# A change to a kernel

A Trainium2 kernel in raw Bass. Each change is traced through the code before it is run; then its result is given, and at the end why.

## The inputs

From the reference program:

~~~python
D_MODEL = 1024
BATCH = 1
SEQ = 512
DEPTH = 1
N_HEADS = 8
N_KV_HEADS = 2
HEAD_DIM = 64
WINDOW = 128
BLOCK = 128
ATTN_Q = N_HEADS * HEAD_DIM
ATTN_KV = N_KV_HEADS * HEAD_DIM
N_BUCKETS = 32
MAX_EXACT = N_BUCKETS // 2
MAX_DISTANCE = 128
GM_WIDTH = 512
GM_GROUPS = 4
GM_GROUP_DIM = GM_WIDTH // GM_GROUPS
GM_CHUNK = 128
IN_WIDTH = ATTN_Q + 2 * ATTN_KV + 2 * GM_WIDTH + 2 * D_MODEL
N_GROUPS = 4
EXPERTS_PER_GROUP = 8
N_EXPERTS = N_GROUPS * EXPERTS_PER_GROUP
TOP_K = 2
D_EXPERT = 512
MOE_BLOCK = 128
EPS = 1e-6
NEG = -1e30
CONV_C = 1024
CONV_W = 31
FOX_HEADS = 16
FOX_HD = 64
FOX_W = FOX_HEADS * FOX_HD
Q_BLOCK = 128
IN_SPLITS = (CONV_C, CONV_C, FOX_W, FOX_W, FOX_W, FOX_HEADS, D_MODEL, D_MODEL)
IN_COLS = sum(IN_SPLITS)
PEER_HEADS = 8
PEER_NKEYS = 128
PEER_EXPERTS = PEER_NKEYS * PEER_NKEYS
PEER_DK = 256
PEER_TOPK = 16
PEER_CHUNK = 128
NEG_2 = -1e30
_drawn_inputs = setup_inputs
def setup_inputs(seed=0):
    out = dict(first_inputs(seed))
    for name, value in second_inputs(seed + 1).items():
        if name != "x":
            out[name + "_2"] = value
    return out
def setup_inputs(seed=0):
    import zlib
    import numpy as np
    out = dict(_drawn_inputs(seed))
    spreads = {}
    factors = {'sinks': 6.549,
     'gm_ln_g': 2.735,
     'b_router_g': 3.079,
     'norm1_g_2': 2.982,
     'conv_ln_g_2': 12.907,
     'conv_ln_b_2': 13.942,
     'normf_g_2': 8.083,
     'gm_ln_b': 3.104,
     'conv_b_2': 5.723,
     'norm2_g_2': 4.976}
    for name, (base, spread) in spreads.items():
        noise = np.random.default_rng([zlib.crc32(name.encode()), seed]).standard_normal(out[name].shape)
        drawn = base * np.exp(spread * noise) if base else spread * noise
        out[name] = jnp.asarray(drawn.astype(out[name].dtype))
    for name, factor in factors.items():
        out[name] = (out[name] * factor).astype(out[name].dtype)
    return out
~~~

## The kernel

This version passes the check below. Parts that the changes do not touch are left out, as marked.

~~~python
import math
from collections import deque
from contextlib import ExitStack, contextmanager
import numpy as np
import concourse.bass as bass
from concourse import mybir
F32 = mybir.dt.float32
F32R = mybir.dt.float32r
BF16 = mybir.dt.bfloat16
U32 = mybir.dt.uint32
I32 = mybir.dt.int32
ALU = mybir.AluOpType
# ... lines 13 to 16 left out
NT = 4
KC = 8
NEG = -1e30
EPS = 1e-6
N_EXP = 32
N_OVER = 7
N_BLK = N_EXP + N_OVER
TD = 128
TDN = T - TD
# ... lines 26 to 31 stand in the diff
def bucket_thresholds():
    n = np.arange(0, 129)
    nf = np.maximum(n, 1).astype(np.float32)
    large = 16 + (np.log(nf / np.float32(16)) / np.float32(math.log(8.0)) * np.float32(16)).astype(np.int32)
    b = np.where(n < 16, n, np.minimum(large, 31))
    return [int(np.argmax(b >= k)) for k in range(32)]
GROUPS = (("w_in", 16), ("p_a", 2), ("p_b", 2), ("w_o", 4), ("moe", 6 * N_EXP), ("w_in2", 28), ("w_fo", 4),
# ... lines 39 to 63 left out
def places(name, first=0, n=None):
    n = dict(GROUPS)[name] - first if n is None else n
    return list(range(FIRST[name] + first, FIRST[name] + first + n))
# ... lines 67 to 71 left out
    ring, last, slots, before, fresh = deque(range(RING + MORE)), {}, [], [], {}
# ... lines 73 to 202 left out
    def wait_ge(self, what, *event):
        if self.box.known or (what, *event) in self.box.at:
            self.reached(*self.box.at[(what, *event)])
# ... lines 206 to 210 left out
    def inc(self, ins, what, *event):
        ins.then_inc(self.box.sem(what), 1)
        self.mine.append(self.note(what, 1, event))
        if self.depth and len(self.mine) >= self.depth:
            self.reached(*self.mine[-self.depth])
# ... lines 216 to 225 left out
    def dma(self, ins, what, *event):
        ins.then_inc(self.box.sem(what), 16)
        self.note(what, 16, event)
class Plan:
    def __init__(self, nc, ctx, I, out):
        self.nc, self.I, self.out = nc, I, out
        n = [0]
        def sb(stack, name, shape, dt=F32):
            n[0] += 1
            return stack.enter_context(nc.sbuf_tensor(f"{name}_{n[0]}", shape, dt))
        self.PS = ctx.enter_context(nc.psum_tensor("PS", [128, 8, 512], F32))
        self.raw = [sb(ctx, f"raw{i}", [128, 4, 512]) for i in range(RING)]
        self.whi = [sb(ctx, f"whi{i}", [128, 4, 512], F32R) for i in range(HRING)]
        self.wlo = [sb(ctx, f"wlo{i}", [128, 4, 512], F32R) for i in range(HRING)]
        self.XT = sb(ctx, "XT", [128, KC, T])
        with ExitStack() as st:
            self.HH = sb(st, "HH", [128, KC, T], F32R)
            self.HL = sb(st, "HL", [128, KC, T], F32R)
        self.raw += [sb(ctx, f"raw{RING + i}", [128, 4, 512]) for i in range(MORE)]
        self.ident = sb(ctx, "ident", [128, 128])
# ... lines 246 to 251 left out
        self.rstd = sb(ctx, "rstd", [128, T])
        self.sq = sb(ctx, "sq", [128, 2, T])
        self.ht = sb(ctx, "ht", [128, 2, T])
        self.hf = sb(ctx, "hf", [128, 2, T])
        self.sg1 = sb(ctx, "sg1", [128, 8])
        self.sg2 = sb(ctx, "sg2", [128, 8])
        self.TB = sb(ctx, "TB", [128, N_BLK, 4], U32)
        over = sb(ctx, "over", [128, N_OVER * 6 + 1], U32)
# ... lines 260 to 266 stand in the diff
        self.cd = dram("c_scratch", (2, 16, T))
        self.spilled = {k: dram(f"{k}_scratch", (128, 8, T)) for k in ("ga", "gb", "q", "k")}
        self.vd = dram("v_scratch", (4, 128, 512))
        self.XD = dram("x5_dram", (T, D))
        self.GD = dram("gates_dram", (TDN // 16, 128, 2048))
        self.SD = dram("acts_dram", (64, 128, 2 * TDN))
        with ExitStack() as st:
            acc = sb(st, "acc", [128, 2, 512])
            self.qT = sb(st, "qT", [128, 4, T])
            self.kT = sb(st, "kT", [128, T])
            self.vN = sb(st, "vN", [128, 4, 128])
# ... lines 278 to 284 stand in the diff
                self.prow = sb(s2, "prow", [128, 640])
                self.prowt = sb(s2, "prowt", [128, 640])
                self.mask = sb(s2, "mask", [128, 2, 16, 128], BF16)
                acc2 = sb(s2, "acc2", [128, 2, 512])
                self.dl = sb(s2, "dl", [128, 3, 8])
                self.dlb = sb(s2, "dlb", [128, 3, 8], BF16)
                self.dbd = sb(s2, "dbd", [128, 3, 4, 8], BF16)
# ... lines 292 to 309 left out
            self.bt = [t[:, :, :].rearrange("p a (b s) -> p (a b) s", b=2) for t in (self.sq, self.ht)]
# ... lines 311 to 318 left out
        with ExitStack() as st:
# ... lines 320 to 323 left out
            for name, shape in (("lgt", (4, 36)), ("gm", (4,)), ("key", (4, 4)), ("io4", (4,)), ("oh4", (4, 4)),
# ... lines 325 to 331 left out
                                ("blk", (8, N_BLK)), ("put", (8, 3, N_BLK)), ("vals", (2, 4, 3)), ("tf", (2, N_BLK))):
# ... lines 333 to 336 left out
        with ExitStack() as st:
# ... lines 338 to 345 left out
            self.io512, self.put = sb(st, "io512", [128, T]), sb(st, "put", [128, T], F32R)
# ... lines 347 to 418 left out
        self.EQF = bass.AP(self.cand, 0, [[1024, 128], [16, 64], [1, 16]])
# ... lines 420 to 423 left out
def mm3(t, dst, wh, wl, xh, xl, first, last, w_moves=False):
    ins = None
    for n, (w, x) in enumerate(((wh, xh), (wh, xl), (wl, xh))):
        a, b = (x, w) if w_moves else (w, x)
        ins = t.matmul(dst, a, b, start=(first and n == 0), stop=(last and n == 2))
    return ins
# ... lines 430 to 432 left out
def pe_project(pe, m, name, ps, form, hi, lo, inputs, empty, tick=None):
    t = pe.e
    for g, p in enumerate(ps):
        h = pe_unit(pe, p)
        for j in range(4):
            if g == 0:
                pe.wait_ge(*empty[j])
            for c in range(4):
# ... lines 441 to 443 left out
                s = slice(128 * j, 128 * j + 128)
                if form == "T":
                    ins = mm3(t, m.PS[:, j, :], m.whi[h][:, c, s], m.wlo[h][:, c, s], hi[:, kc, :], lo[:, kc, :],
                              first, last)
                else:
                    ins = mm3(t, m.PS[:, j, :], m.whi[h][:, c, :], m.wlo[h][:, c, :], hi[:, kc, s], lo[:, kc, s],
                              first, last, w_moves=True)
            if g == len(ps) - 1:
                pe.inc(ins, "bank", name, j)
# ... lines 453 to 458 left out
def pe_sum_squares(pe, m, r, empty):
    t = pe.e
    pe.wait_ge(*empty)
    pe.wait_ge("const", "ones")
    for kc in range(KC):
# ... lines 464 to 466 left out
def pe_modulation(pe, m, nb):
# ... lines 468 to 476 left out
    pe.wait_ge("const", "ones")
# ... lines 478 to 482 left out
        ins = t.matmul(dst, m.acc[nb if nb < 4 else nb % 2][:, 128 * j:128 * j + 128], m.ones[:, 0:1], start=(nb > 0), stop=True)
# ... lines 484 to 488 left out
    return inputs
def pe_bias(pe, m):
    t = pe.e
    for step in range(8):
# ... lines 493 to 511 stand in the diff
    for n in range(9):
        if n < 8:
            blk, g = LOCAL[n]
# ... lines 515 to 521 stand in the diff
                pe.wait_ge("sc", n - 1)
            pe.wait_ge("ev", "q", 3)
            for j in range(4):
                ins = t.matmul(m.PS[:, 4 + j // 2, 256 * (j % 2) + lo:256 * (j % 2) + 256],
                               m.qT[p0:p1, j, 128 * blk:128 * blk + 128],
                               m.kT[p0:p1, 128 * blk - 128 + lo:128 * blk + 128], start=True, stop=True)
            pe.inc(ins, "score", n)
        yield
        if n:
            k, i = n - 1, (n - 1) % 2
            pe.wait_ge("share", k)
            pe.wait_ge("const", "ident")
            for c2 in ((0, 1) if LOCAL[k][0] else (1,)):
                bank = (7, 4)[c2]
                if c2 == 0:
                    pe.wait_ge("rstd", 0)
# ... lines 538 to 543 left out
                for j in range(4):
                    ins = t.transpose(m.PS[:, bank, 128 * j:128 * j + 128],
                                      m.S[:, i, j, 128 * c2:128 * c2 + 128], m.ident[:, :])
                pe.inc(ins, "turn", k, c2)
        yield
        if n:
            k = n - 1
            blk, g = LOCAL[k]
# ... lines 552 to 557 stand in the diff
                ins = t.matmul(m.PS[:, 5, :], m.vN[:, blk - 1 + c2, :],
                               m.Pt[:, c2, :, :].rearrange("p j q -> p (j q)"),
                               start=(i == 0), stop=(i == len(cs) - 1))
            pe.inc(ins, "attend", k)
        yield
    for g in range(4):
        bank = (4, 5, 7)[g % 3]
# ... lines 565 to 567 left out
        for i in range(NT):
            ins = t.matmul(m.PS[:, bank, 128 * i:128 * i + 128], m.gvN[:, i, 128 * g:128 * g + 128],
                           m.gwT[:, g, :], start=True, stop=True)
        pe.inc(ins, "sgu", g)
        yield
# ... lines 573 to 577 left out
    def tick(p, j):
        nonlocal k
        if k >= 0:
            if k == 0:
                pe.wait_ge("gate_a", 3)
            pe.wait_ge("sq", 1, k)
            pe.inc(pe.e.matmul(m.PS[:, 7, :], m.ones[:, :], m.sq[:, k % 2, :], start=(k == 0), stop=(k == KC - 1)),
                   "ssq", 1, k)
        k += 1
    return tick
def pe_first(pe, m):
    t = pe.e
    pe_sum_squares(pe, m, 0, ("const", "ones"))
# ... lines 591 to 594 left out
    def tick(p, j):
        next(side, None)
        modulate(p, j)
# ... lines 598 to 600 left out
    none = [("const", "ones")] * 4
    pe_project(pe, m, "gv", places("w_in", 0, 2), "N", m.HH, m.HL, h1, none, tick)
    pe_project(pe, m, "gu", places("w_in", 2, 2), "T", m.HH, m.HL, h1, [("ev", "gv", j) for j in range(4)], tick)
    h0, h1_ = pe_unit(pe, 4), pe_unit(pe, 5)
    hs = (h0, h1_)
    pe.wait_ge("ev", "gu", 1)
    for kc in range(KC):
        h = hs[kc // 4]
# ... lines 609 to 626 stand in the diff
    before = "q"
    for name, first in (("ga0", 8), ("ga1", 10), ("gb0", 12), ("gb1", 14)):
        pe_project(pe, m, name, places("w_in", first, 2), "T", m.HH, m.HL, h1,
                   [("ev", before, j) for j in range(4)], tick)
        before = name
# ... lines 632 to 634 left out
    pe_project(pe, m, "pa0", places("p_a", 0, 1), "T", m.HH, m.HL, pa, [("ev", "gb1", j) for j in range(4)],
               modulate)
    pe_project(pe, m, "pa1", places("p_a", 1, 1), "T", m.HH, m.HL, pa, [("evv", "pa0", j) for j in range(4)],
               modulate)
    HH4, HL4 = m.HH[:, 4:8, :], m.HL[:, 4:8, :]
# ... lines 640 to 642 left out
    pe_project(pe, m, "wo0", places("w_o", 0, 2), "T", m.HH, m.HL, mg, [("evv", "pb1", j) for j in range(4)])
    tick = pe_late_squares(pe, m)
    pe_project(pe, m, "wo1", places("w_o", 2, 2), "T", m.HH, m.HL, mg, [("evv", "wo0", j) for j in range(4)], tick)
# ... lines 646 to 648 left out
def pe_route(pe, m):
# ... lines 650 to 652 left out
    for kc in range(KC):
        pe.wait_ge("ha", 1, kc)
        ins = t.matmul(m.PS[0:36, 0, :], m.wr[:, kc, :], m.H2[:, kc, :], start=(kc == 0), stop=(kc == KC - 1))
    pe.inc(ins, "logit", 0)
    pe.wait_ge("lgt")
    for i in range(NT):
        ins = t.transpose(m.PS[:, 1, 256 + 36 * i:292 + 36 * i], m.lgT[:, 128 * i:128 * i + 128], m.ident[0:36, 0:36])
    pe.inc(ins, "lturn")
    pe.wait_ge("attend", 7)
    for i in range(NT):
        for half in range(2):
            bank = 2 + 2 * (i % 2) + half
            if i > 1:
                pe.wait_ge("hrow", i - 2, half)
            for c in range(4):
                ins = t.transpose(m.PS[:, bank, 128 * c:128 * c + 128],
                                  m.H2[:, 4 * half + c, 128 * i:128 * i + 128], m.ident[:, :])
# ... lines 670 to 681 left out
    for n in range(8):
        ins = t.matmul(m.PS[:, 2, 0:3 * N_BLK], R["slot"][:, n, :], R["put"][:, n, :, :].rearrange("p c b -> p (c b)"),
# ... lines 684 to 686 left out
def pe_turn_x(pe, m, b, over):
# ... lines 688 to 691 left out
    for half in range(2):
        if (b > N_EXP) if over else b:
            pe.wait_ge(o + "xlo_m", b - 1, half)
        for c in range(4):
            ins = t.transpose(m.PS[:, 4 + half, 128 * c:128 * c + 128],
                              (m.xlast if last else m.xg[:, i, :])[:, 512 * half + 128 * c:512 * half + 128 * c + 128],
                              m.ident[:, :])
# ... lines 699 to 705 left out
        ins = t.transpose(m.PS[:, 6, 128 * c:128 * c + 128], m.hid[:, b % 2, 128 * c:128 * c + 128], m.ident[:, :])
    pe.inc(ins, o + "hidt", b)
def pe_expert_unit(pe, m, b, k):
    i, p = b % 2, expert_place(b, k)
    h = pe_unit(pe, p)
    if k < 4:
        bank = k // 2
        if b and k % 2 == 0:
            pe.wait_ge(("silu", "hid")[bank], b - 1)
        pe.wait_ge("xlo_m", b, 1)
        hi, lo = (x[:, i, 4 * (k % 2):4 * (k % 2) + 4, :] for x in (m.xh, m.xl))
    else:
        bank = k - 2
# ... lines 719 to 723 left out
        ins = mm3(pe.e, m.PS[:, bank, :], m.whi[h][:, c, :], m.wlo[h][:, c, :], hi[:, c, :], lo[:, c, :],
                  c == 0 and k not in (1, 3), c == 3 and k not in (0, 2), w_moves=True)
# ... lines 726 to 729 left out
    for which in range(2):
# ... lines 731 to 756 left out
def pe_experts(pe, m):
# ... lines 758 to 785 left out
    def turned(kc, i):
        t.matmul(m.PS[:, kc, 128 * i:128 * i + 128], m.ym[i][:, 0, 128 * kc:128 * kc + 128], m.ident[:, :],
                 is_transpose=True, start=(i == 0), stop=False)
    for i in range(NT):
        pe.wait_ge("summed", i)
        for kc in YTURN[:6]:
            turned(kc, i)
    for kc in YTURN[6:]:
# ... lines 794 to 796 left out
    pe.wait_ge("put")
    pe.wait_ge("ylo", 1)
    for kc in YTURN:
# ... lines 800 to 804 left out
        for n, kc in enumerate(YTURN):
# ... lines 806 to 814 left out
    if tick in MEAN_AT:
# ... lines 816 to 845 left out
    if tick in SLOT_AT:
# ... lines 847 to 862 left out
    def tick(p, j):
        pe_heads(pe, m, 4 * (p - first) + j)
        pe_conv(pe, m, 4 * (p - first) + j)
    before = None
# ... lines 867 to 870 left out
        before = name
# ... lines 872 to 942 left out
        ins = t.matmul(m.PS[:, k % 4, 128 * i:128 * i + 128], m.qT2[k % 2][:, 128 * i:128 * i + 128], m.kk[:, k, :],
                       start=True, stop=True)
# ... lines 945 to 968 left out
def pe_peer(pe, m):
    t = pe.e
    h = pe_split_input(pe, 4)
    for u in range(64):
# ... lines 973 to 975 left out
        for ci in range(2):
# ... lines 977 to 981 left out
            for kc in range(KC):
                o = 1024 * ci + 128 * kc
                h(kc)
                ins = mm3(t, m.PS[:, n % 4, 0:TDN], wh[:, o:o + 128], wl[:, o:o + 128], m.HH[:, kc, TD:],
                          m.HL[:, kc, TD:], kc == 0, kc == KC - 1)
# ... lines 987 to 996 left out
    for u in range(64):
# ... lines 998 to 1000 left out
        wh, wl = (w[hh][:, :, :].rearrange("p a b -> p (a b)") for w in (m.whi, m.wlo))
        k = u % 4
        for ci in range(2):
            for i in range(TD // 128, NT):
                for half in range(2):
                    bank = 2 * i + half - TD // 64
# ... lines 1007 to 1010 left out
                    s = slice(128 * i, 128 * i + 128)
                    ins = mm3(t, m.PS[:, bank, :], m.HH[:, 2 * k + ci, s], m.HL[:, 2 * k + ci, s], wh[:, o:o + 512],
# ... lines 1013 to 1025 left out
def act_high(a, m, upto):
    while a.n_split <= min(upto, m.last_split):
# ... lines 1028 to 1031 left out
        a.inc(a.e.activation(m.whi[p % HRING][:, :, :], m.raw[RAW_SLOT[load_of(p)]][:, :, :], ACT.Copy), "hi", p)
        a.n_split += 1
def act_project(a, m, name, ps, evac, tick=None, high=0):
    for g, p in enumerate(ps):
        for j in range(4):
            if j == high:
                act_high(a, m, p + HRING - 1)
            if evac and g == len(ps) - 1:
                a.wait_ge("bank", name, j)
                evac(j)
            if tick:
                tick()
def act_squares(a, m, r, ready):
    for kc in range(KC):
        ready(kc)
        a.wait_ge("const", "eps")
# ... lines 1048 to 1053 left out
    a.inc(a.e.activation(m.rstd[:, :], m.PS[:, 7, :], ACT.Sqrt, bias=m.epst[:, 0:1], scale=1.0 / D), "rstd", r)
def act_warm(a, m, func):
    a.own()
    a.inc(a.e.activation(m.warm[:, :], m.epst[:, :], func), "warm")
def act_split_input(a, m, r, kc, src, dst=None):
    a.inc(a.e.activation(m.HH[:, kc if dst is None else dst, :], src, ACT.Copy), "xhi", r, kc)
# ... lines 1060 to 1073 stand in the diff
    for n in range(9):
        if n == 3:
            a.wait_ge("bnst", 3)
            a.inc(s.activation(m.sd4[:, :], m.mv[:, :, 1], ACT.Sqrt, bias=m.epst[:, 0:1]), "sdev")
        yield
        if n:
            k = n - 1
            for c2 in ((0, 1) if LOCAL[k][0] else (1,)):
# ... lines 1082 to 1084 left out
                a.inc(s.activation(m.Pt[:, c2, :, :].rearrange("p j q -> p (j q)"), m.PS[:, (7, 4)[c2], :],
                                   ACT.Copy), "pt", k, c2)
# ... lines 1087 to 1094 left out
        yield
        if n:
            k = n - 1
            blk, g = LOCAL[k]
            p0, p1 = 64 * g, 64 * g + 64
            a.wait_ge("attend", k)
            a.inc(s.activation(m.qT[p0:p1, :, 128 * blk:128 * blk + 128],
                               m.PS[p0:p1, 5, :].rearrange("p (j q) -> p j q", j=4), ACT.Copy), "ya", k)
        yield
    for g in range(4):
        yield
def act_first(a, m):
# ... lines 1107 to 1111 left out
    a.wait_ge("const", "eps")
# ... lines 1113 to 1116 left out
    for kc in range(KC + 1):
        if kc < KC:
# ... lines 1119 to 1122 left out
            a.inc(s.activation(m.hf[:, i, :], m.ht[:, i, :], ACT.Identity, scale=m.sg1[:, kc:kc + 1],
                               bias=m.mod[:, kc:kc + 1]), "ha", 0, kc)
        if kc:
            a.wait_ge("ha", 0, kc - 1)
            act_split_input(a, m, 1, kc - 1, m.hf[:, (kc - 1) % 2, :])
    side = act_bias(a, m)
    def tick():
        next(side, None)
    def put(dst, func, name):
        def evac(j):
            a.inc(s.activation(dst(j), m.PS[:, j, :], func), "ev", name, j)
        return evac
    act_project(a, m, "gv", places("w_in", 0, 2), put(lambda j: m.gvN[:, j, :], ACT.Gelu_apprx_tanh, "gv"), tick)
    act_project(a, m, "gu", places("w_in", 2, 2), put(lambda j: m.guT[:, j, :], ACT.Gelu_apprx_tanh, "gu"), tick)
    act_high(a, m, 6)
# ... lines 1138 to 1145 stand in the diff
    side, count = act_local(a, m), 0
    def tick():
        nonlocal count
        next(side, None)
        if count == 30:
            a.mark("local_done")
        if count > 27:
            a.wait_ge("ya", 7)
            a.wait_ge("used", places("w_in")[14])
            act_split_input(a, m, "pa", count - 28, m.qT[:, count - 28, :])
        count += 1
    for which, w in enumerate(("ga", "gb")):
        for n in range(2):
            def stash(j, which=which, n=n, w=w):
# ... lines 1160 to 1162 left out
                a.inc(s.activation(m.hf[:, k % 2, :], m.PS[:, j, :], ACT.Tanh, scale=0.5), "ev", f"{w}{n}", j)
            act_project(a, m, f"{w}{n}", places("w_in", 8 + 4 * which + 2 * n, 2), stash, tick)
    a.wait_ge("bank", "gb1", 3)
# ... lines 1166 to 1168 left out
    for name, p in (("pa0", 16), ("pa1", 17), ("pb0", 18)):
        act_project(a, m, name, [p], None)
    a.wait_ge("bank", "pa1", 3)
# ... lines 1172 to 1177 left out
    act_project(a, m, "pb1", [19], None, early)
    a.wait_ge("bank", "pb1", 3)
# ... lines 1180 to 1182 left out
    act_project(a, m, "wo0", places("w_o", 0, 2), None)
    act_warm(a, m, ACT.Sqrt)
    kc = 0
# ... lines 1186 to 1191 left out
    act_project(a, m, "wo1", places("w_o", 2, 2), None, first_squares)
    a.mark("first_done")
    for kc in range(2, KC):
# ... lines 1195 to 1199 left out
    a.inc(s.activation(m.rstd[:, :], m.PS[:, 7, :], ACT.Sqrt, bias=m.epst[:, 0:1], scale=1.0 / D), "rstd", 1)
# ... lines 1201 to 1204 left out
    for kc in range(KC):
# ... lines 1206 to 1317 left out
    for kc in YTURN:
# ... lines 1319 to 1323 left out
    for kc in range(KC):
# ... lines 1325 to 1393 left out
    if tick in SLOT_AT and SLOT_AT[tick][1] == 0 and SLOT_AT[tick][0] < 15:
# ... lines 1395 to 1407 left out
    def tick():
        nonlocal t
        act_heads(a, m, t)
        act_conv(a, m, t)
        act_halves(a, m, t, fo - 4, "y", lambda k: m.Y[k], lambda k: ("yhead", 2 * k + 1),
                   (("used", places("w_in2")[26]), ("bank", "sb1", 3)))
        act_halves(a, m, t, co - 4, "z", lambda k: m.zo[:, k, :], lambda k: ("zact", k),
                   (("used", places("w_fo")[2]), ("bank", "fo1", 3)))
        act_halves(a, m, t, out - 4, "mix", lambda k: m.mixed[:, k, :], lambda k: ("mixed2", k),
                   (("used", places("w_co")[2]), ("bank", "co1", 3)))
        t += 1
# ... lines 1419 to 1479 left out
def act_scores(a, m):
# ... lines 1481 to 1488 left out
    for kc in range(KC):
# ... lines 1490 to 1502 left out
    for n in range(4):
# ... lines 1504 to 1507 left out
        for g in range(2):
            act_high(a, m, FIRST["wq"] + 2 * n + g + HRING - 1)
            for j in range(4):
                if g:
                    k = 4 * n + j
                    a.wait_ge("bank", "wq", k)
# ... lines 1514 to 1564 left out
    def activation(n):
        u, ci = divmod(n, 2)
        a.wait_ge("up", n)
        if u > 1:
            a.wait_ge(f"act_out{u % 2}", u - 2)
        a.inc(s.activation(m.sS[u % 2][:, ci, :], m.PS[:, n % 4, 0:TDN], ACT.Gelu_apprx_tanh), "act", n)
        if ci:
            a.own()
            a.dma(s.dma_start(m.SD[u, :, :], m.sS[u % 2][:, :, :].rearrange("p c t -> p (c t)")),
                  f"act_out{u % 2}", u)
# ... lines 1575 to 1578 left out
        for step in PEER[n][1]:
# ... lines 1580 to 1582 left out
        for step in PEER[n][2]:
# ... lines 1584 to 1607 left out
def dve_low(v, m, upto):
    while v.n_split <= min(upto, m.last_split):
# ... lines 1610 to 1615 left out
        v.inc(v.e.tensor_tensor(m.wlo[h][:, :, :], m.raw[RAW_SLOT[load_of(p)]][:, :, :],
                                m.whi[h][:, :, :].bitcast(F32), ALU.subtract), "lo_v", p)
# ... lines 1618 to 1630 left out
        kc = 4 * g + c
# ... lines 1632 to 1641 left out
def dve_project(v, m, name, ps, evac, tick=None, low=0):
    for g, p in enumerate(ps):
        for j in range(4):
            if j == low:
                dve_low(v, m, p + HRING - 1)
            if evac and g == len(ps) - 1:
                v.wait_ge("bank", name, j)
# ... lines 1649 to 1651 left out
def dve_inverse(v, m, r):
    v.wait_ge("rstd", r)
    v.inc(v.e.reciprocal(m.rstd[:, :], m.rstd[:, :]), "rinv", r)
    v.own()
def dve_split_input(v, m, r, kc, src, dst=None):
    v.wait_ge("xhi", r, kc)
    d = kc if dst is None else dst
    v.inc(v.e.tensor_tensor(m.HL[:, d, :], src, m.HH[:, d, :].bitcast(F32), ALU.subtract), "xlo", r, kc)
def dve_bias(v, m):
# ... lines 1661 to 1673 left out
    v.own()
    for i in range(3):
        for s in range(4):
            v.inc(e.tensor_copy(m.dbd[32 * s:32 * s + 32, i, s, :], m.dlb[32 * s:32 * s + 32, i, :]), "bprep")
    v.also("dbd")
# ... lines 1679 to 1685 stand in the diff
              "mask", step)
        yield
        if step:
            yield
            yield
def dve_gate_norm(v, m):
    e = v.e
    for i in range(NT):
        v.wait_ge("ev", "gv", i)
# ... lines 1695 to 1697 left out
        yield
    yield
# ... lines 1700 to 1702 left out
    for i in range(NT):
# ... lines 1704 to 1708 left out
        yield
        v.own()
        v.inc(e.tensor_tensor(m.gvN[:, i, :], m.gvN[:, i, :], m.lnb[:, :], ALU.add), "vn", i)
        yield
def dve_local(v, m):
    e = v.e
    norm = dve_gate_norm(v, m)
    for n in range(9):
        if n < 8:
            blk, g = LOCAL[n]
            i = n % 2
            lo = 0 if blk else 128
            sk = m.snk[:, 4 * g:4 * g + 4]
            v.wait_ge(f"bt{i}", n)
            if n > 1:
                v.wait_ge("turn", n - 2, 1)
            if not blk:
                v.inc(e.memset(m.S[:, i, :, 0:128], 0.0), "scz", n, 0)
                v.own()
                v.inc(e.tensor_tensor(m.S[:, i, :, 0:128], m.S[:, i, :, 0:128], m.bt[i][:, :, 0:128], ALU.add),
                      "scz", n, 1)
            v.wait_ge("score", n)
            for half in range(2):
                ins = e.scalar_tensor_tensor(
                    out=m.S[:, i, 2 * half:2 * half + 2, lo:256],
                    in0=m.PS[:, 4 + half, :].rearrange("p (j s) -> p j s", j=2)[:, :, lo:256],
                    scalar=0.125, in1=m.bt[i][:, 2 * half:2 * half + 2, lo:256], op0=ALU.mult, op1=ALU.add)
# ... lines 1736 to 1745 left out
        yield
        next(norm, None)
        next(norm, None)
        yield
# ... lines 1750 to 1760 left out
    for g in range(4):
        bank = (4, 5, 7)[g % 3]
# ... lines 1763 to 1768 left out
        v.wait_ge("ev", "gu", g)
# ... lines 1770 to 1793 left out
    v.inc(e.scalar_tensor_tensor(out=m.sg1[:, :], in0=m.mod[:, 8:16], scalar=1.0, in1=m.col("n1g"),
                                 op0=ALU.add, op1=ALU.mult), "sg1")
    for kc in range(KC):
# ... lines 1797 to 1799 left out
    def tick():
        next(side, None)
# ... lines 1802 to 1809 left out
    def tick():
        nonlocal count
        next(side, None)
        if count == 30:
            v.mark("local_done")
        if count > 27:
            dve_split_input(v, m, "pa", count - 28, m.qT[:, count - 28, :])
        count += 1
# ... lines 1818 to 1855 left out
    v.inc(e.scalar_tensor_tensor(out=m.sg2[:, :], in0=m.mod[:, 32:40], scalar=1.0, in1=m.col("n2g"),
                                 op0=ALU.add, op1=ALU.mult), "sg2")
# ... lines 1858 to 1875 left out
    for kc in range(KC):
# ... lines 1877 to 1932 left out
        step(e.scalar_tensor_tensor(out=ov[:, :], in0=R["cnt"][:, :], scalar=lim, in1=ov[:, :],
                                    op0=ALU.is_gt, op1=ALU.add))
# ... lines 1935 to 1941 left out
        step(e.scalar_tensor_tensor(out=qq[:, :, :], in0=rk[:, :, :], scalar=lim, in1=qq[:, :, :],
                                    op0=ALU.is_ge, op1=ALU.add))
    step(e.scalar_tensor_tensor(out=dst[:, :, :], in0=qq[:, :, :], scalar=-128.0, in1=rk[:, :, :],
                                op0=ALU.mult, op1=ALU.add))
    step(e.scalar_tensor_tensor(out=tm2[:, :, :], in0=qq[:, :, :], scalar=31.0, in1=ost[:, :, :],
                                op0=ALU.add, op1=ALU.add))
    step(e.tensor_tensor(tm2[:, :, :], tm2[:, :, :], eid[:, :, :], ALU.subtract))
    step(e.scalar_tensor_tensor(out=tm2[:, :, :], in0=qq[:, :, :], scalar=0.0, in1=tm2[:, :, :],
                                op0=ALU.is_gt, op1=ALU.mult))
    step(e.tensor_tensor(tm2[:, :, :], tm2[:, :, :], eid[:, :, :], ALU.add))
    v.inc(e.tensor_tensor(R["blk"][:, :, :], bc(R["io128"], 0, [[128, 128], [0, 8], [1, N_BLK]]),
                          bc(tm2, 0, [[8, 128], [1, 8], [0, N_BLK]]), ALU.is_equal), "route")
# ... lines 1954 to 1956 left out
    v.inc(e.tensor_tensor(R["put"][:, :, :, :], bc(R["blk"], 0, [[8 * N_BLK, 128], [N_BLK, 8], [0, 3], [1, N_BLK]]),
                          bc(R["vals"], 0, [[24, 128], [3, 8], [1, 3], [0, N_BLK]]), ALU.mult), "placed")
# ... lines 1959 to 2016 left out
def dve_experts(v, m):
# ... lines 2018 to 2043 left out
    v.inc(e.tensor_scalar(m.put[:, :], m.io512[:, :], m.warm[:, 0:1], None, ALU.is_equal), "put")
# ... lines 2045 to 2047 left out
        v.inc(e.scalar_tensor_tensor(out=m.ylo[:, 512 * n:512 * n + 512], in0=m.PS[:, 2 + n, :],
                                     scalar=m.TB[:, last, 2:3].bitcast(F32),
                                     in1=m.yhi[:, 512 * n:512 * n + 512].bitcast(F32), op0=ALU.mult,
                                     op1=ALU.subtract), "ylo", n)
# ... lines 2052 to 2063 left out
    for kc in YTURN:
        v.wait_ge("yturn", kc)
        v.inc(e.scalar_tensor_tensor(out=m.XT[:, kc, :], in0=m.PS[:, kc, :], scalar=m.mod[:, 40 + kc:41 + kc],
                                     in1=m.XT[:, kc, :], op0=ALU.mult, op1=ALU.add), "x3", kc)
    dve_low(v, m, FIRST["w_in2"] + 1)
    r3 = m.ht[:, 0, :]
    v.wait_ge("rstd", 3)
    v.inc(e.reciprocal(r3, r3), "rinv", 3)
    v.own()
    for kc in range(KC + 1):
# ... lines 2074 to 2108 left out
def dve_heads(v, m, tick):
    e = v.e
    for lag in (2, 1):
# ... lines 2112 to 2118 left out
        else:
            bank = 4 + n % 2
# ... lines 2121 to 2130 left out
def dve_second(v, m):
# ... lines 2132 to 2134 left out
    def tick():
        nonlocal t
        dve_heads(v, m, t)
        dve_conv(v, m, t)
        if t == 4:
            dve_inverse(v, m, 2)
        if 5 <= t < 5 + KC:
            kc = t - 5
            v.inc(e.scalar_tensor_tensor(out=m.XT[:, kc, :], in0=m.XT[:, kc, :], scalar=m.col("fg")[:, kc:kc + 1],
                                         in1=m.rstd[:, :], op0=ALU.mult, op1=ALU.mult), "nx", 2, kc)
        if 0 <= t - fo + 4 < 8:
            dve_split_input(v, m, "y", t - fo + 4, m.Y[t - fo + 4])
        if 0 <= t - co + 4 < 8:
            dve_split_input(v, m, "z", t - co + 4, m.zo[:, t - co + 4, :])
        if 0 <= t - out + 4 < 8:
            dve_split_input(v, m, "mix", t - out + 4, m.mixed[:, t - out + 4, :])
        t += 1
    def gate(n):
        def evac(j):
            k = 4 * n + j
            v.wait_ge("ev", f"ag{n}", j)
# ... lines 2156 to 2207 left out
    for kc in range(KC + 1):
# ... lines 2209 to 2239 left out
        v.inc(e.match_replace(out=work, in_to_replace=vals[:, 0:8], in_values=src, imm_value=-3e38), "top")
# ... lines 2241 to 2258 left out
    v.inc(e.scalar_tensor_tensor(out=m.paf[:, :, :], in0=quarter, scalar=-12.0, in1=fine, op0=ALU.add,
                                 op1=ALU.max), "pick")
    v.own()
    v.inc(e.scalar_tensor_tensor(out=fine, in0=m.paf[:, :, :], scalar=-16.0, in1=whole, op0=ALU.mult,
                                 op1=ALU.add), "pick")
    v.inc(e.scalar_tensor_tensor(out=quarter, in0=m.paf[:, :, :], scalar=-4.0, in1=whole, op0=ALU.mult,
                                 op1=ALU.add), "pick")
    v.own()
    v.inc(e.scalar_tensor_tensor(out=second, in0=quarter, scalar=-48.0, in1=fine, op0=ALU.add, op1=ALU.max),
          "pick")
# ... lines 2269 to 2289 left out
        which, half = divmod(r - 4, 2)
# ... lines 2291 to 2352 left out
        v.inc(e.scalar_tensor_tensor(out=m.accg, in0=m.gbuf[i], scalar=m.act0[:, s:s + 1], in1=m.accg,
                                     op0=ALU.mult, op1=ALU.add), "acc0", step)
    v.also("row_free", step)
def dve_peer(v, m):
# ... lines 2357 to 2360 left out
        for step in PEER[n][1]:
# ... lines 2362 to 2364 left out
        for step in PEER[n][0]:
            dve_choice_step(v, m, step)
        for step in PEER[n][2]:
# ... lines 2368 to 2373 left out
    def prepare(u):
# ... lines 2375 to 2377 left out
        sa = bass.AP(m.sA[i], 0, [[2 * TDN, 128], [TDN, 2], [16, NG], [1, 16]])
        v.inc(e.tensor_tensor(sa, sa, bass.AP(m.Gin[g % 2], 32 * k, [[m.GSTR[g % 2], 128], [16, 2], [128, NG], [1, 16]]),
                              ALU.mult), "gated", u)
        v.wait_ge("ahi", u)
        v.inc(e.tensor_tensor(m.HL[:, 2 * k:2 * k + 2, TD:], m.sA[i][:, :, :],
                              m.HH[:, 2 * k:2 * k + 2, TD:].bitcast(F32), ALU.subtract), "alo", u)
# ... lines 2384 to 2392 left out
    def scaled(i):
# ... lines 2394 to 2396 left out
        v.inc(e.tensor_scalar(m.diag[i], m.ident[:, :], m.ss[:, i:i + 1], None, ALU.mult), "diag", i)
    def output(i):
        for half in range(2):
            v.wait_ge("oturn", i, half)
            v.inc(e.tensor_tensor(m.OT[half][:, :, 128 * i:128 * i + 128],
                                  m.PS[:, LAST_BANKS[i] + half, :].rearrange("p (c q) -> p c q", c=4),
                                  bass.AP(m.cols, 8 * NCOL["nfg"] + 4 * half,
# ... lines 2404 to 2408 left out
    for i in range(1, NT):
        for half in range(2):
            bank = 2 * i + half - TD // 64
            o = 512 * half
            v.inc(e.tensor_tensor(m.X6[:, i, o:o + 512], m.PS[:, bank, :], m.X6[:, i, o:o + 512], ALU.add),
# ... lines 2414 to 2424 left out
def pool_first(g, m):
    e, I = g.e, m.I
    pool_set(g, e.memset(m.ident[:, :], 0.0), "const", "ident0")
    pool_set(g, e.memset(m.ones[:, :], 1.0), "const", "ones")
    pool_set(g, e.memset(m.epst[:, :], EPS), "const", "eps")
    pool_set(g, e.memset(m.eps2[:, :], EPS * EPS), "const", "eps2")
    pool_set(g, e.affine_select(out=m.ident[:, :], in_=m.ident[:, :], compare_op=ALU.not_equal, fill=1.0, base=0,
                                pattern=[[-1, 128]], channel_multiplier=1), "const", "ident")
# ... lines 2433 to 2462 stand in the diff
    g.mark("bias_done")
    g.wait_all("bias_done")
    g.dma(e.dma_start(m.lng[:, :], bass.AP(I["gm_ln_g"].tensor, 0, [[0, 128], [1, 512]])), "gm_in", 0)
    g.dma(e.dma_start(m.lnb[:, :], bass.AP(I["gm_ln_b"].tensor, 0, [[0, 128], [1, 512]])), "gm_in", 0)
    g.dma(e.dma_start(m.gwT[:, :, :], I["gm_w"]), "gm_in", 0)
    g.dma(e.dma_start(m.bsr[:, :, :].rearrange("p g t -> p (g t)"), bass.AP(I["gm_b"].tensor, 0, [[0, 128], [1, 512]])),
# ... lines 2469 to 2471 left out
    g.inc(e.affine_select(out=m.gwT[:, :, :], in_=m.gwT[:, :, :], compare_op=ALU.is_ge, fill=0.0, base=0,
                          pattern=[[0, 4], [1, 128]], channel_multiplier=-1), "gw")
    def gate(k):
        which, r = divmod(k, 8)
        g.wait_ge("ev", f"{('ga', 'gb')[which]}{r // 4}", r % 4)
        g.dma(e.dma_start(m.sgd[which][:, r, :], m.hf[:, k % 2, :]), f"gate_out{k % 2}", k)
# ... lines 2478 to 2500 left out
def pool_route(g, m):
    e, I, R = g.e, m.I, m.R
    g.dma(e.dma_start(m.wr[:, :, :], I["w_r"]), "w_r", 0)
    g.dma(e.dma_start(m.br[:, :], bass.AP(I["b_r"].tensor, 0, [[1, 36], [1, 1]])), "w_r")
# ... lines 2505 to 2519 left out
    fg = bass.AP(m.cols, NCOL["fg"] * 8, [[(len(COLS) + 6) * 8, 128], [1, 8], [0, 128]])
# ... lines 2521 to 2782 left out
def layouts(a):
# ... lines 2784 to 2805 left out
    gu, gv, ga, gb = w[:, 768:1280], w[:, 1280:1792], w[:, 1792:2816], w[:, 2816:3840]
# ... lines 2807 to 2857 left out
~~~

## The check

Each version is built for the chip and then run in the instruction-level simulator with its race detector on. The run must end, and the outputs must be finite and agree with the reference within bounds. A version can fail by a data race, a semaphore race, a deadlock, NaN or inf, wrong values, a read of memory that it has not written, or a refusal by the build. The simulator fills memory that was never written with NaN and refuses most reads of bytes that still belong to an earlier tile. The race detector takes semaphore waits and drains, with what follows from them, as order. Queue order serves between TensorE's matmuls and transposes, except in the row-tile case below; on another engine it does not order a compute instruction's write after an earlier compute instruction's read, whatever the distance. It also counts as data races, when nothing orders them, two engines on one PSUM bank and 32-partition quadrant, reads included; two matmuls from different row tiles of one tiling mode into one bank and quadrant; and two Pool instructions in which different Q7 cores both read or both write the same 16 partitions, the cores being counted from each operand's start partition. A wait on an engine's compute instruction covers its earlier compute instructions. Most reads of SBUF or PSUM bytes last written under another tensor's name are refused, padding included.

## Change 1, to the kernel above

~~~diff
--- before.py
+++ after.py
@@ -26,6 +26,8 @@
 NG = TDN // 16
 RING = 4
 MORE = 4
+BIAS_HEAD = 33 * 256
+BIAS_BLOCK = 32 * BIAS_HEAD
 HRING = 3
 COLS = ("n1g", "n2g", "fg", "n1g2", "clg", "clb", "n2g2", "nfg", "cb", "c")
 NCOL = {name: i for i, name in enumerate(COLS)}
@@ -260,7 +262,7 @@
         self.IX, self.n_over = over[:, 0:N_OVER * 6], over[:, N_OVER * 6:]
         def dram(name, shape, dt=F32):
             return nc.dram_tensor(name, shape, dt)
-        self.biasd = dram("bias_scratch", (8 * 4 * 128 * 256,))
+        self.biasd = dram("bias_scratch", (4 * BIAS_BLOCK,))
         self.sgd = [dram(f"sg{i}_scratch", (128, 8, T)) for i in range(2)]
         self.h2d = dram("h2_scratch", (T, D))
         self.y2 = dram("y2_scratch", (2 * T, D))
@@ -278,7 +280,7 @@
             self.gvN = sb(st, "gvN", [128, 4, 512])
             self.guT = sb(st, "guT", [128, 4, T])
             self.bcol = sb(st, "bcol", [128, 32])
-            self.bev = sb(st, "bev", [32, 16, 128])
+            self.bev = sb(st, "bev", [128, 4, 512])
             with ExitStack() as s2:
                 self.negt = sb(s2, "negt", [128, 256])
                 self.prow_i = sb(s2, "prow_i", [128, 640], I32)
@@ -493,19 +495,18 @@
         yield
         pe.wait_ge("mask", step)
         pe.wait_ge("dbd")
-        for n in range(4):
-            if n == 2:
-                yield
-            bank = 4 + n % 2
-            if step or n > 1:
-                k = 4 * step + n - 2
-                pe.wait_ge("bev", k // 4, k % 4)
-            for i in range(3):
-                ins = t.matmul(m.PS[0:32, bank, :], m.dbd[:, i, :, :].rearrange("p s h -> p (s h)"),
+        if step > 1:
+            pe.wait_ge("bev", step - 2)
+        for i in range(3):
+            for n in range(4):
+                ins = t.matmul(m.PS[32 * n:32 * n + 32, 4 + step % 2, :], m.dbd[:, i, :, :].rearrange("p s h -> p (s h)"),
                                m.mask[:, step % 2, 4 * n:4 * n + 4, :].rearrange("p q r -> p (q r)"),
-                               start=(i == 0), stop=(i == 2))
-            pe.inc(ins, "biasp", step, n)
+                               start=(i == 0), stop=(i == 2), tile_position=(0, 32 * n), skip_group_check=True)
+        pe.inc(ins, "biasp", step)
         yield
+        yield
+def bias_rows(blk, s, h):
+    return 96 + BIAS_BLOCK * blk + BIAS_HEAD * (8 * s + h) - 32 * s
 LOCAL = [(blk, g) for blk in range(4) for g in range(2)]
 def pe_local(pe, m):
     t = pe.e
@@ -515,7 +516,7 @@
             lo = 0 if blk else 128
             p0, p1 = 64 * g, 64 * g + 64
             if n == 0:
-                pe.wait_ge("bev", 7, 3)
+                pe.wait_ge("bev", 7)
             else:
                 pe.wait_ge("pt", n - 2, 1) if n > 1 else None
                 pe.wait_ge("ya", n - 2) if n > 1 else None
@@ -552,6 +553,7 @@
             cs = (0, 1) if blk else (1,)
             pe.wait_ge("pt", k, 1)
             pe.wait_ge("sc", min(n, 7))
+            pe.wait_ge("vrow")
             if n == 8:
                 pe.wait_ge("ya", 6)
             for i, c2 in enumerate(cs):
@@ -609,18 +611,25 @@
         ins = mm3(t, m.PS[:, 0, :], m.whi[h][:, kc % 4, 0:128], m.wlo[h][:, kc % 4, 0:128], m.HH[:, kc, :],
                   m.HL[:, kc, :], kc == 0, kc == 7)
     pe.inc(ins, "bank", "k", 0)
-    for i in range(NT):
-        for kc in range(KC):
-            h = hs[kc // 4]
-            s = slice(128 * i, 128 * i + 128)
-            ins = mm3(t, m.PS[:, 1, s], m.whi[h][:, kc % 4, 128:256], m.wlo[h][:, kc % 4, 128:256], m.HH[:, kc, s],
-                      m.HL[:, kc, s], kc == 0, kc == 7, w_moves=True)
+    for kc in range(KC):
+        h = hs[kc // 4]
+        ins = mm3(t, m.PS[:, 1, :], m.whi[h][:, kc % 4, 128:256], m.wlo[h][:, kc % 4, 128:256], m.HH[:, kc, :],
+                  m.HL[:, kc, :], kc == 0, kc == 7)
     pe.inc(ins, "bank", "v", 0)
     pe.also("used", 4)
     pe.also("used", 5)
     modulate(5, 3)
+    def turned(p, j):
+        tick(p, j)
+        if j == 3 and p == places("w_in")[6]:
+            pe.wait_ge("ev", "v", 0)
+            pe.wait_ge("rstd", 0)
+            pe.wait_ge("const", "ident")
+            for i in range(NT):
+                ins = t.transpose(m.PS[:, 7, 128 * i:128 * i + 128], m.hf[:, 0, 128 * i:128 * i + 128], m.ident[:, :])
+            pe.inc(ins, "vturn")
     pe_project(pe, m, "q", places("w_in", 6, 2), "T", m.HH, m.HL, h1,
-               [("ev", "k", 0), ("ev", "v", 0), ("ev", "gu", 2), ("ev", "gu", 3)], tick)
+               [("ev", "k", 0), ("ev", "v", 0), ("ev", "gu", 2), ("ev", "gu", 3)], turned)
     drain(side)
     pe.mark("bias_done")
     side = pe_local(pe, m)
@@ -1060,14 +1069,11 @@
 def act_bias(a, m):
     for step in range(8):
         yield
-        for n in range(4):
-            if n == 2:
-                yield
-            a.wait_ge("biasp", step, n)
-            if step:
-                a.wait_ge("bias_out", step - 1)
-            a.inc(a.e.activation(m.bev[:, 4 * n:4 * n + 4, :].rearrange("p q r -> p (q r)"),
-                                 m.PS[0:32, 4 + n % 2, :], ACT.Copy), "bev", step, n)
+        yield
+        a.wait_ge("biasp", step)
+        if step > 3:
+            a.wait_ge(f"bias_out{step % 4}", step - 4)
+        a.inc(a.e.activation(m.bev[:, step % 4, :], m.PS[:, 4 + step % 2, :], ACT.Copy), "bev", step)
         yield
 def act_local(a, m):
     s = a.e
@@ -1138,8 +1144,13 @@
     a.wait_ge("bank", "k", 0)
     a.inc(s.activation(m.kT[:, :], m.PS[:, 0, :], ACT.Copy), "ev", "k", 0)
     a.wait_ge("bank", "v", 0)
-    a.inc(s.activation(m.vN[:, :, :].rearrange("p i n -> p (i n)"), m.PS[:, 1, :], ACT.Copy), "ev", "v", 0)
-    act_project(a, m, "q", places("w_in", 6, 2), put(lambda j: m.qT[:, j, :], ACT.Copy, "q"), tick)
+    a.inc(s.activation(m.hf[:, 0, :], m.PS[:, 1, :], ACT.Copy), "ev", "v", 0)
+    def query(j):
+        if j == 0:
+            a.wait_ge("vturn")
+            a.inc(s.activation(m.vN[:, :, :].rearrange("p i n -> p (i n)"), m.PS[:, 7, :], ACT.Copy), "vrow")
+        put(lambda j: m.qT[:, j, :], ACT.Copy, "q")(j)
+    act_project(a, m, "q", places("w_in", 6, 2), query, tick)
     drain(side)
     a.mark("bias_done")
     a.wait_all("bias_done")
@@ -1679,7 +1690,7 @@
     for step in range(8):
         blk, q0 = step // 2, 16 * (step % 2)
         if step > 1:
-            v.wait_ge("biasp", step - 2, 3)
+            v.wait_ge("biasp", step - 2)
         v.inc(e.tensor_tensor(m.mask[:, step % 2, :, :],
                               bass.AP(m.prow, 128 * blk + 127 + q0, [[640, 128], [1, 16], [0, 128]]),
                               bass.AP(m.prowt, 128 * blk + q0, [[640, 128], [1, 16], [1, 128]]), ALU.is_ge),
@@ -2433,30 +2444,36 @@
     pool_set(g, e.memset(m.dbd[:, :, :, :], 0.0), "const2", "dbd0")
     pool_set(g, e.memset(m.negt[:, :], NEG), "const2", "negt")
     g.wait_ge("hi", 1)
-    g.dma(e.dma_start(bass.AP(m.biasd, 0, [[256, 128], [128 * 256, 32], [1, 256]]),
-                      bass.AP(m.negt, 0, [[256, 128], [0, 32], [1, 256]])), "bias_fill", 0)
+    g.dma(e.dma_start(bass.AP(m.biasd, 0, [[256, 128], [128 * 256, 33], [1, 256]]),
+                      bass.AP(m.negt, 0, [[256, 128], [0, 33], [1, 256]])), "bias_fill", 0)
     def bias(n):
         blk, gr = LOCAL[n]
         if n > 1:
             g.wait_ge("sc", n - 2)
-            g.wait_ge("bias_out", 2 * blk + 1)
+            g.wait_ge(f"bias_out{2 * blk % 4}", 2 * blk)
+            g.wait_ge(f"bias_out{(2 * blk + 1) % 4}", 2 * blk + 1)
         else:
             g.wait_ge(*(("ssq", 0, KC - 1), ("ha", 0, KC - 1))[n])
             g.wait_ge("bias_fill", 1)
-        g.dma(e.dma_start(m.bt[n % 2][:, :, :], bass.AP(m.biasd, (4 * gr * 4 + blk) * 128 * 256,
-                                                        [[256, 128], [4 * 128 * 256, 4], [1, 256]])), f"bt{n % 2}", n)
+        for s in range(4):
+            g.dma(e.dma_start(m.bt[n % 2][32 * s:32 * s + 32, :, :],
+                              bass.AP(m.biasd, bias_rows(blk, s, 4 * gr), [[256, 32], [BIAS_HEAD, 4], [1, 256]])),
+                  f"bt{n % 2}", n)
     for step in range(8):
         blk, q0 = step // 2, 16 * (step % 2)
-        g.wait_ge("bev", step, 3)
+        g.wait_ge("bev", step)
         g.wait_ge("bias_fill", 0)
-        for s in range(4):
-            g.dma(e.dma_start(bass.AP(m.biasd, blk * 128 * 256 + (32 * s + q0) * 257 + 1,
-                                      [[4 * 128 * 256, 8], [257, 16], [1, 128]]),
-                              m.bev[8 * s:8 * s + 8, :, :]), "bias_out", step)
+        for n in range(4):
+            g.dma(e.dma_start(bass.AP(m.biasd, bias_rows(blk, 0, 0) + (q0 + 4 * n) * 257 + 1,
+                                      [[BIAS_HEAD, 32], [257, 4], [1, 128]]),
+                              m.bev[32 * n:32 * n + 32, step % 4, :].rearrange("p (q r) -> p q r", q=4)),
+                  f"bias_out{step % 4}", step)
         if step == 2:
-            g.wait_ge("bias_out", 1)
-            g.dma(e.dma_start(bass.AP(m.biasd, 0, [[256, 128], [4 * 128 * 256, 8], [1, 128]]),
-                              bass.AP(m.negt, 0, [[256, 128], [0, 8], [1, 128]])), "bias_fill", 1)
+            g.wait_ge("bias_out0", 0)
+            g.wait_ge("bias_out1", 1)
+            for s in range(4):
+                g.dma(e.dma_start(bass.AP(m.biasd, bias_rows(0, s, 0), [[256, 32], [BIAS_HEAD, 8], [1, 128]]),
+                                  bass.AP(m.negt, 0, [[256, 32], [0, 8], [1, 128]])), "bias_fill", 1)
         if step == 3:
             bias(0)
             bias(1)
~~~

### Trace

1. Hunks in order.
   - Constants BIAS_HEAD = 8448, BIAS_BLOCK = 270336.
   - `biasd` resized to four blocks.
   - `bev` becomes [128,4,512].
   - `pe_bias` uses four column tiles per bank, banks 4 and 5 alternating, with one `biasp` per step. `bias_rows` is added.
   - `pe_local` waits `bev 7`, and `vrow` before attend.
   - V is projected transposed into bank 1; `turned` transposes `hf[:,0]` into bank 7 (`vturn`).
   - `act_bias` does one copy per step, gated by `bias_out{step%4}`.
   - ACT writes V to `hf`, later bank 7 to `vN` (`vrow`).
   - DVE's mask wait is renamed.
   - Pool fill, bias loads and scatters use the new layout and four semaphores.

2. Space. Old `bev`: 16·128·4 = 8192 bytes per partition. New: 4·512·4 = 8192. There is no growth. DRAM fill: 128·256·33 = 1081344 elements, and 4·270336 = 1081344, so the fill covers `biasd` exactly.

3. Does the scatter address match the load? Scatter for lane m = 8s+h and local query q writes 96 + BLOCK·blk + HEAD·m + 257q + 1 + r. Load row q starts at 96 + BLOCK·blk + HEAD·m − 32s + 256q. The column is therefore 32s + q + 1 + r, the same as the old `(32 * s + q0) * 257 + 1` form. For s=3, q=31, r=127 the column is 255. The largest scattered offset within a head is 96+7967+1+127 = 8191; the largest read (s=0) is 96+7936+255 = 8287; both are below 8448.

4. Can a load row see a neighbour's data? Row q−1 ends at 96+257q−129. A load at s=3 starts at 256q, which would need q ≥ 33, while q ≤ 31. Row q+1 starts at 96+257q+258, past the load end 96−32s+256q+255. The other cells hold NEG from the fill. For block 0, the second fill writes columns 0..127 of each s view by the same formula, [32, 8, 128] on both sides. The rows agree.

5. Lane order. `dbd` rearranged to (s h) gives 32 output lanes 8s+h, and tile n takes `mask[..., 4*n:4*n+4, :]`, landing in partitions 32n. The scatter for n starts at `(q0 + 4 * n) * 257` and reads `bev[32*n:32*n+32, step % 4, :]` as q=4, r=128. For step 7, n=3: q0=16, rows 28..31. All 32 local queries are written.

6. Are the column tiles legal? K=128, M=32, output partition 32n, `tile_position=(0, 32 * n)`. The Trainium skill's TensorE page requires the column tile to equal the output's start partition at 0/32/64/96, which holds. The PSUM page states that `first_mm` clears one bank on the quadrants written, so four interleaved groups in four quadrants do not clear one another. All share row tile 0, so the row-tile conflict does not arise. Each output is 512 fp32, one bank.

7. Bank ownership. PE step s writes bank 4+s%2 after `bev s-2`. Step 0 uses 4, step 1 uses 5, step 2 waits `bev 0`, step 7 waits `bev 5`. ACT reads after `biasp s`, attached to the last matmul. The local scores wait `bev 7`, which covers all ACT copies. No PE/ACT overlap on a bank remains. The modulation bank stands in left-out lines.

8. Does the rearrangement of yields deadlock? Each generator still yields three times per step. PE works at tick 3s+1, ACT at 3s+2. PE step 6 at tick 19 needs `bev 4`, done by ACT at tick 14. ACT step 4 needs `bias_out0` event 0, which Pool issued in its first trip. Pool's `bias(0)` and `bias(1)` come at step 3 and need early `ssq` and `ha` events plus `bias_fill 1`. No cycle appears.

9. `bev` reuse. ACT overwrites slot 0 at step 4 after `bias_out0` event 0 (64 = four DMAs of 16). Pool issues step 4 only after `bev 4`, so increments 65..128 follow a completed 64. The same holds for slots 1 to 3. A later Pool wait for `bias_out2` event 2 can be met only by step 2's increments, because step 6 follows them. Splitting the name into four avoids a shared count across up to four steps in flight, the hazard the skill's DMA page describes. Closed.

10. DRAM order. Scatters follow `bias_fill 0`. The second fill follows `bias_out0` 0 and `bias_out1` 1. Block 0 loads follow `bias_fill 1`. Later blocks wait both of their steps by name: blk 1 takes 2 and 3; blk 3 takes `bias_out2` 6 and `bias_out3` 7. The waits formerly implied by one counter are now explicit. The four DMAs of one event go to disjoint partitions of `bt`, and DVE's wait on the event covers 64 counts, as several DMAs per event already did for `bias_out`.

11. V values. `mm3` without `w_moves` gives bank 1 = [feature, token], 512 columns. Transposing each 128 columns of `hf[:, 0]` gives [token, feature] at 128i, the old `vN` layout. `hf` and `ident` are both fp32.

12. Is the write to `hf[:, 0]` ordered after its old readers? Those are ACT's split of kc=6 and DVE's `HL` subtract. ACT queue order alone would not serve. However, DVE waits `xhi 1 6` and signals `xlo 1 6`, the projections need that input, and ACT waits `bank v` from PE. The chain covers both. The next writer is the tanh stash of ga0; ACT has by then waited `vturn`.

13. Bank 7. `turned` waits `rstd 0`, so ACT's earlier read is complete. It runs at p=6, j=3, before PE's `bank q 0`; ACT waits `vturn` only after `bank q 0`, so no cycle forms. The next PE write to bank 7 is the c2=0 turn for k=2 at n=3. PE has waited `vrow` at attend k=0, n=1; turns for k=0 and 1 use bank 4 only. `vN` is first read after the same wait. This closes both the collision and the unwritten read.

14. Semaphore names grow by five; the allocator and its total are in left-out lines, so no count is possible.

15. Forecast. Addresses, lanes, banks and counts close. The riskiest new access is the reuse of bank 7 for the V transpose between `rstd 0` and the local turns; `pe.wait_ge("rstd", 0)` before it and `pe.wait_ge("vrow")` after it close it. The expectation is a pass.

Verdict before the run: it passes the check (chance of passing: 83 in 100).

### Result

The version passed the check. It also gave the right result on a Trainium2 chip.

## Why change 1 passed

A near version failed with a semaphore race:

~~~text
SemaphoreRace: Pool (I-1105) waits for semaphore $147 s_bias_out >= 128, which can be met by Pool (I-1090) (incremented it to 16), Pool (I-1091) (incremented it to 32), Pool (I-1092) (incremented it to 48), Pool (I-1093) (incremented it to 64), Pool (I-1095) (incremented it to 80), Pool (I-1096) (incremented it to 96), Pool (I-1097) (incremented it to 112), Pool (I-1098) (incremented it to 128) and also by Pool (I-1095) (incremented it to 80), Pool (I-1096) (incremented it to 96), Pool (I-1097) (incremented it to 112), Pool (I-1098) (incremented it to 128), Pool (I-1100) (incremented it to 144), Pool (I-1101) (incremented it to 160), Pool (I-1102) (incremented it to 176), Pool (I-1103) (incr [cut]
~~~

From that version to this one:

~~~diff
--- before.py
+++ after.py
@@ -1073,5 +1073,5 @@
         a.wait_ge("biasp", step)
         if step > 3:
-            a.wait_ge("bias_out", step - 4)
+            a.wait_ge(f"bias_out{step % 4}", step - 4)
         a.inc(a.e.activation(m.bev[:, step % 4, :], m.PS[:, 4 + step % 2, :], ACT.Copy), "bev", step)
         yield
@@ -2451,5 +2451,6 @@
         if n > 1:
             g.wait_ge("sc", n - 2)
-            g.wait_ge("bias_out", 2 * blk + 1)
+            g.wait_ge(f"bias_out{2 * blk % 4}", 2 * blk)
+            g.wait_ge(f"bias_out{(2 * blk + 1) % 4}", 2 * blk + 1)
         else:
             g.wait_ge(*(("ssq", 0, KC - 1), ("ha", 0, KC - 1))[n])
@@ -2467,7 +2468,8 @@
                                       [[BIAS_HEAD, 32], [257, 4], [1, 128]]),
                               m.bev[32 * n:32 * n + 32, step % 4, :].rearrange("p (q r) -> p q r", q=4)),
-                  "bias_out", step)
+                  f"bias_out{step % 4}", step)
         if step == 2:
-            g.wait_ge("bias_out", 1)
+            g.wait_ge("bias_out0", 0)
+            g.wait_ge("bias_out1", 1)
             for s in range(4):
                 g.dma(e.dma_start(bass.AP(m.biasd, bias_rows(0, s, 0), [[256, 32], [BIAS_HEAD, 8], [1, 128]]),
~~~

The easiest place to break was counting the scatters. `bev` now has four slots, and ACT waits for a scatter only at `if step > 3:`, so scatters of several steps can be in flight. Each step adds 4·16 = 64.

In the near version they all counted on `bias_out`. At `if step == 2`, Pool has already issued step 2's four DMAs (likely I-1100 to I-1103) when it waits for `bias_out` event 1, that is >= 128 (I-1105). Those increments can help reach 128 while a DMA of step 0 or 1 is unfinished. The message lists them as an alternative way to meet the wait.

With `f"bias_out{step % 4}"`, each semaphore serves one slot. Its next use, by step s+4, is issued after `g.wait_ge("bev", step)`. That `bev` follows ACT's `a.wait_ge(f"bias_out{step % 4}", step - 4)`, so the first 64 are complete before count 65 can begin. Loads of blocks 1 to 3 therefore wait for both steps of their block by name; those of block 0 wait for `bias_fill` 1, which Pool issues after waiting for steps 0 and 1.

The old kernel kept one counter safe because ACT waited for `bias_out` of `step - 1` before filling `bev`. The message reports the fault; the skill's DMA page gives the rule against it: one semaphore per in-flight slot, not one per stream.

The trace in hindsight. The forecast was right. Step 9 decided it: it found that a shared count would span several steps in flight, and closed each of the four semaphores through `bev` and ACT's wait. Step 10 added that both steps of each later block are now waited for by name. The pass settles, for the simulator, step 6's four column tiles in one bank, step 13's reuse of bank 7, and step 14's open semaphore total, which rested on left-out lines, as did the modulation bank in step 7. The chip run separately gave the right result.

To carry over. When a buffer filled or drained by DMA gets more slots, check whether a later slot's DMAs can be issued before a wait on an earlier count of the same semaphore and before the DMAs that this wait counts are known to be complete. If they can, look for one semaphore per slot and a completed wait before each reuse.
